# A change to a kernel

A Trainium2 kernel in Tile. Each change is traced through the code before it is run; then its result is given, and at the end why.

## The inputs

From the reference program:

~~~python
D_MODEL = 1024
BATCH = 1
SEQ = 256
DEPTH = 1
N_META = 16
CHUNK = 128
Q_BLOCK = 128
PAD = CHUNK - N_META
D_SSD = 2 * D_MODEL
SSD_HEAD_DIM = 64
H_SSD = D_SSD // SSD_HEAD_DIM
SSD_GROUPS = 4
D_STATE = 128
CONV_K = 4
CONV_DIM = D_SSD + 2 * SSD_GROUPS * D_STATE
H_ATT = 16
ATT_HEAD_DIM = 64
D_ATT = H_ATT * ATT_HEAD_DIM
N_COLS = D_SSD + CONV_DIM + H_SSD + D_ATT + 3 * D_ATT + H_ATT + 2 * D_MODEL
EPS = 1e-6
DEPTH_2 = 2
CONV_CH = 512
N_HEADS = 8
HEAD_DIM = 64
ATTN_CH = N_HEADS * HEAD_DIM
D_MIX = CONV_CH + ATTN_CH
D_IN = 2 * CONV_CH + 3 * ATTN_CH
CONV_K_2 = 31
GRID_W = 64
WIN_R = 8
WIN_C = 16
Q_CB = 16
N_CB = GRID_W // Q_CB
BAND_C = Q_CB + WIN_C
D_FF = 2816
N_EXPERTS = 8
TOP_K = 2
D_FF_EXPERT = 3584
MOE_BLK = 128
N_DENSE = (DEPTH_2 + 1) // 2
N_MOE = DEPTH_2 // 2
D_PLE = 256
LN_EPS = 1e-5
DEEPNORM_ALPHA = (2.0 * DEPTH_2) ** 0.25
DEEPNORM_BETA = (8.0 * DEPTH_2) ** -0.25
_drawn_inputs = setup_inputs
def setup_inputs(seed=0):
    out = dict(first_inputs(seed))
    for name, value in second_inputs(seed + 1).items():
        if name != "x":
            out[name + "_2"] = value
    return out
def setup_inputs(seed=0):
    import zlib
    import numpy as np
    out = dict(_drawn_inputs(seed))
    spreads = {}
    factors = {'b_in_2': 5.729,
     'conv_b_2': 5.953,
     'conv_ln_g_2': 7.331,
     'conv_ln_b_2': 14.11,
     'rpb_2': 64.0,
     'ple_gate_b_2': 25.535,
     'b_out_2': 3.403}
    for name, (base, spread) in spreads.items():
        noise = np.random.default_rng([zlib.crc32(name.encode()), seed]).standard_normal(out[name].shape)
        drawn = base * np.exp(spread * noise) if base else spread * noise
        out[name] = __import__('jax').numpy.asarray(drawn.astype(out[name].dtype))
    for name, factor in factors.items():
        out[name] = (out[name] * factor).astype(out[name].dtype)
    return out
~~~

## The kernel

This version passes the check below. Parts that the changes do not touch are left out, as marked.

~~~python
from contextlib import ExitStack
import numpy as np
import concourse.bass as bass
import concourse.tile as tile
from concourse import mybir
F32 = mybir.dt.float32
F32R = mybir.dt.float32r
BF16 = mybir.dt.bfloat16
I32 = mybir.dt.int32
AF = mybir.ActivationFunctionType
OP = mybir.AluOpType
AX = mybir.AxisListType
PSUM = bass.MemoryType.PSUM
P = 128
D = 1024
NT = 2
KD = 8
META = 16
TALL = META + NT * P
UNIT = 2048
# ... lines 21 to 30 left out
NE = 8
FE = 3584
NJ = FE // 512
def _kt(w):
    k, n = w.shape
# ... lines 36 to 38 left out
def _cols(w):
    return [_flat(_kt(w[:, c:c + 256])) for c in range(0, w.shape[1], 256)]
def _rows(w, width):
    n = UNIT // width
    out = []
    for c in range(0, w.shape[1], width):
        t = _kt(w[:, c:c + width])
        out += [_flat(t[:, k:k + n]) for k in range(0, t.shape[1], n)]
# ... lines 47 to 87 left out
def _stream_moe(w1, w3, w2):
    out = np.empty((NE, 6 * NJ, P, UNIT), np.float32)
    for e in range(NE):
        for j in range(NJ):
# ... lines 92 to 95 left out
def _consts():
    i = np.arange(P)
    ident = np.eye(P)
# ... lines 99 to 105 left out
    return np.concatenate([ident, tri, stri, caus, sgn, iota, less], 1).astype(np.float32)
_, C_TRI, C_STRI, C_CAUS, C_SGN, C_IOTA, C_LESS = 0, 128, 256, 384, 512, 513, 641
# ... lines 108 to 116 left out
def _per_part(v):
    return np.ascontiguousarray(v.reshape(-1, P).T)
def _host(i):
    g = {k: np.asarray(v) for k, v in i.items()}
    a = {}
    w_in = g["w_in"][0]
    a["x"] = g["x"].reshape(NT, P, D)
    a["meta"] = g["meta_tokens"]
    a["ws"] = np.stack(_stream1(w_in, g["w_proj_ssd"][0], g["w_proj_att"][0], g["w_out"][0]))
    a["wdf"] = _flat(_kt(np.concatenate([w_in[:, O_DT:O_DT + 32], w_in[:, O_F:O_F + 16]], 1)))
    a["consts"] = _consts()
    cw = g["conv_w"][0]
    bdf = np.zeros((P, 1), np.float32)
    bdf[:32, 0] = g["dt_bias"][0]
    bdf[32:48, 0] = g["fgate_bias"][0]
    a["cols1"] = np.concatenate(
        [bdf, _per_part(g["conv_b"][0])] + [_per_part(cw[t]) for t in range(4)]
        + [_per_part(g["gate_bias"][0])], 1)
    a["rows1"] = np.concatenate([g["norm_pre"][0], g["ssd_norm"][0], g["norm_post"][0],
                                 g["a_log"][0], g["d_skip"][0]])[None]
    a["ws2"], a["cols2"], a["rows2"], a["rpb"], a["pT"] = [], [], [], [], []
    dr, dc = _rpb_index()
    for l in range(2):
        a["ws2"] += _stream_mix(g["w_in_2"][l], g["w_out_2"][l], g["ple_w_2"][l], g["ple_gate_w_2"][l])
        if l == 0:
            a["ws2"] += _stream_ffn(g["ffn_w1_2"][0], g["ffn_w3_2"][0], g["ffn_w2_2"][0])
        a["cols2"].append(np.concatenate(
            [_per_part(g["b_in_2"][l])] + [_per_part(g["conv_w_2"][l][t]) for t in range(31)]
            + [_per_part(g[n][l]) for n in ("conv_b_2", "conv_ln_g_2", "conv_ln_b_2")], 1))
        a["rows2"].append(np.stack([g[n][l] for n in ("b_out_2", "ln1_g_2", "ln1_b_2", "ple_gate_b_2",
                                                     "ln2_g_2", "ln2_b_2")]))
        t = np.pad(g["rpb_2"][l], ((0, 0), (0, 0), (0, 1)), constant_values=NEG)[:, dr, dc].reshape(4, 2, NT, P, NT * P)
        a["rpb"].append(t.transpose(0, 3, 1, 2, 4).reshape(4, P, 1024))
        a["pT"].append(_kt(np.ascontiguousarray(g["p_2"][l, 0].T)))
    a["ws2"], a["cols2"], a["rows2"], a["rpb"], a["pT"] = (
        np.stack(a[n]) for n in ("ws2", "cols2", "rows2", "rpb", "pT"))
    a["rows_in"] = np.stack([g["ln_in_g_2"], g["ln_in_b_2"]])
    a["wm"] = _stream_moe(g["moe_w1_2"][0], g["moe_w3_2"][0], g["moe_w2_2"][0])
    a["wr"] = np.concatenate([_flat(_kt(g["w_router_2"][0])), _per_part(g["ln2_g_2"][1]), _per_part(g["ln2_b_2"][1])], 1)
    return a
R_PRE, R_SSD, R_POST, R_AL = 0, 1024, 3072, 4096
def _steps(order):
    return [(e, order[:i].count(e)) for i, e in enumerate(order)]
def _moe_order(steps):
# ... lines 161 to 170 stand in the diff
WHOLE = [a + i for a in (0, 52) for i in (1, 2, 3, 4, 15, 16)]
FIXED = [e for e, _ in _moe_order(STEPS)].index(4)
class Unit:
    def __init__(self, raw, parts, width):
        self.raw = raw.rearrange("p (k c) -> p k c", c=width)
        self.parts = [[t.rearrange("p (k c) -> p k c", c=width) for t in p] for p in parts]
        self.n = UNIT // width
    def __call__(self, k, c=slice(None)):
        i, k = divmod(k, self.n // len(self.parts))
        return [t[:, k, c] for t in self.parts[i]]
class Kern:
    def __init__(self, tc, ctx, A, nring=(4, 3)):
        self.tc, self.nc, self.A, self.ctx = tc, tc.nc, A, ctx
        nc = self.nc
        self.dram = ctx.enter_context(tc.tile_pool(name="dram", bufs=1, space=bass.MemoryType.DRAM))
        self.const = ctx.enter_context(tc.tile_pool(name="const", bufs=1))
        self.rawp = ctx.enter_context(tc.tile_pool(name="rawp", bufs=nring[0]))
        self.splp = ctx.enter_context(tc.tile_pool(name="splp", bufs=HALVES * nring[1]))
        self.small = ctx.enter_context(tc.tile_pool(name="small", bufs=2))
        self.ps = ctx.enter_context(tc.tile_pool(name="ps", bufs=1, space=PSUM))
        self.hold = ctx.enter_context(ExitStack())
        self.x1 = self.hold.enter_context(tc.tile_pool(name="hold", bufs=1, side="right")).tile([P, NT, D], F32, name="ha")
        self.raws, self.spls = [self.rawp] * nring[0], [self.splp] * (HALVES * nring[1])
        self.ahead, self.ready = 2, []
        self.srcs = [(A["ws"][i],) for i in range(A["ws"].shape[0])]
        self.srcs += [(A["ws2"][i], i not in WHOLE) for i in range(A["ws2"].shape[0])]
        if "wm" in A:
            self.srcs += [(A["wm"][0, u], e in WIDE) for e, u in _moe_order(STEPS)[:FIXED]]
    def load_ident(self):
        self.cst = self.const.tile([P, N_CONST], F32, name="cst")
        self.nc.scalar.dma_start(self.cst[:, :P], self.A["consts"][:, :P])
        self.ident = self.cst[:, :P]
    def load_consts(self):
        nc, c = self.nc, self.cst
        nc.sync.dma_start(c[:, P:], self.A["consts"][:, P:])
        self.tri = c[:, C_TRI:C_TRI + P]
        self.stri = c[:, C_STRI:C_STRI + P]
        self.sgn = c[:, C_SGN:C_SGN + 1]
        self.ones = self.const.tile([P, P], F32, name="ones")
        nc.gpsimd.memset(self.ones, 1.0)
        self.identb = self.const.tile([P, P], BF16, name="identb")
        nc.vector.tensor_copy(self.identb, self.ident)
        self.nidentb = self.const.tile([P, P], BF16, name="nidentb")
        nc.vector.tensor_scalar(self.nidentb, self.ident, -1.0, None, op0=OP.mult)
# ... lines 215 to 218 left out
    def bank(self, shape, name):
        return self.ps.tile(shape, F32, name=name, bufs=2 if name == "tp" else 3)
    def prepare(self, src, split=True):
        nc = self.nc
        raw = self.next_of(self.raws).tile([P, UNIT], F32, name="raw")
        nc.sync.dma_start(raw, src)
        out, w = [], UNIT // HALVES
        for i in range(HALVES if split else 0):
# ... lines 227 to 229 left out
            x = raw[:, w * i:w * i + w]
            nc.scalar.copy(hi, x)
            nc.vector.tensor_sub(lo, x, hi.bitcast(F32))
            out.append((hi, lo))
        return raw, out
    def next_of(self, pools):
        pools.append(pools.pop(0))
        return pools[-1]
    def rows_unit(self, width):
        while self.srcs and len(self.ready) <= self.ahead:
            self.ready.append(self.prepare(*self.srcs.pop(0)))
        return Unit(*self.ready.pop(0), width)
    def cols_unit(self):
        return self.rows_unit(256)
# ... lines 244 to 248 left out
    def f_out(self, out, w, c, x, t0, t1):
        n = w.n
        for k in range(n):
# ... lines 252 to 254 left out
            else:
                self.nc.tensor.matmul(out, w.raw[:, k, c:c + P], x[2][:, k, t0:t1], start=k == 0, stop=k == n - 1)
    def t_out(self, outs, w, k0, x, t0, kall):
        n = w.n
        for tb in range(NT):
            for k in range(n):
                kk = k0 + k
                s = slice(t0 + tb * P, t0 + (tb + 1) * P)
                self.mm3(outs[tb], x[0][:, kk, s], x[1][:, kk, s], *w(k),
                         kk == 0, kk == kall - 1)
    def t_jobs(self, jobs, x, t0=0):
        for tb in range(NT):
            s = slice(t0 + tb * P, t0 + (tb + 1) * P)
            for outs, w, ks in jobs:
                for k, kk, start, stop in ks:
                    if w.parts:
                        self.mm3(outs[tb], x[0][:, kk, s], x[1][:, kk, s], *w(k), start, stop)
                    else:
                        self.nc.tensor.matmul(outs[tb], x[2][:, kk, s], w.raw[:, k], start=start, stop=stop)
# ... lines 274 to 276 left out
    def rstd(self, v, n=P):
        nc = self.nc
        y, t, p = (self.small.tile([P, 2], F32, name="rs_" + c)[:n, :v.shape[1]] for c in "ytp")
        nc.vector.tensor_scalar(y.bitcast(I32), v.bitcast(I32), -0.5, 1597463007.0,
                                op0=OP.mult, op1=OP.add)
        def vyy():
            if v.shape[1] == 1:
# ... lines 284 to 295 left out
    def row(self, pool, src, off, n, name, bufs=None, eng=None):
# ... lines 297 to 300 left out
    def all_rows(self, src, r0, n, c0, width):
        w = src.shape[1]
# ... lines 303 to 310 left out
    def first_block(self):
        tc, nc, A = self.tc, self.nc, self.A
        with ExitStack() as ctx:
            ph = ctx.enter_context(tc.tile_pool(name="b1", bufs=1))
            u = (ph.tile([P, KD, TALL], F32R, name="uhi"), ph.tile([P, KD, TALL], F32R, name="ulo"))
            self.cols1 = ph.tile([P, 137], F32, name="cols1")
            with tc.tile_pool(name="dts", bufs=1, side="right") as rp:
                wdf = rp.tile([P, KD * 48], F32, name="wdf")
# ... lines 319 to 323 left out
            with tc.tile_pool(name="ssd", bufs=1, side="right") as sp:
                af = self.x1.rearrange("p a b -> p (a b)").rearrange("p (k t) -> p k t", t=NT * P)
                with tc.tile_pool(name="att", bufs=1) as ap:
# ... lines 327 to 333 left out
                p1 = yp.tile([P, KD, NT * P], F32, name="p1")
# ... lines 335 to 347 left out
            with tc.tile_pool(name="mrg", bufs=1, side="right") as mp:
# ... lines 349 to 356 left out
    def b1_norm(self, u, others):
        tc, nc, A = self.tc, self.nc, self.A
        with tc.tile_pool(name="nrm", bufs=1, side="right") as pool:
            xs = []
            self.load_ident()
            xm = pool.tile([META, D], F32, name="xm")
            for tb in range(NT):
                x = pool.tile([P, D], F32, name=f"x{tb}")
                nc.sync.dma_start(x, A["x"][tb])
                xs.append((x, P, META + tb * P))
                if tb == 0:
                    g = self.row(pool, A["rows1"], R_PRE, D, "gpre", eng=nc.sync)
                    nc.sync.dma_start(xm, A["meta"])
                    xs.append((xm, META, 0))
            others()
            self.load_consts()
            for x, n, c0 in xs:
# ... lines 374 to 376 left out
                for h in range(2):
                    tp = self.bank([P, 4, P], "tp")
                    for k in range(4):
                        nc.tensor.transpose(tp[:, k, :n], xn[:, (4 * h + k) * P:(4 * h + k + 1) * P],
                                            self.ident[:n, :n])
                    self.split(u[0][:, 4 * h:4 * h + 4, c0:c0 + n], u[1][:, 4 * h:4 * h + 4, c0:c0 + n],
                               tp[:, :, :n])
    def b1_dt(self, sc, rp, u, raw, al):
# ... lines 385 to 391 left out
        with tc.tile_pool(name="dt", bufs=1, side="right") as pool:
            hi = pool.tile([P, KD, N], F32R, name="wdfh")
            lo = pool.tile([P, KD, N], F32R, name="wdfl")
            self.split(hi, lo, raw.rearrange("p (k c) -> p k c", c=N))
            acc = self.bank([P, TALL], "acc")[:N]
            for k in range(KD):
                self.mm3(acc, hi[:, k], lo[:, k], u[0][:, k], u[1][:, k], k == 0, k == KD - 1)
# ... lines 399 to 418 left out
            for c, (a, b) in enumerate(cks):
                nc.tensor.transpose(tp[:b - a, c, :], x[:, a:b], self.ident[:N, :N])
# ... lines 421 to 425 left out
        sm = self.bank([P, 8, 32], "sm")
# ... lines 427 to 472 left out
        for src, dst, n, ck in ((nckn, self.rnck, 16, cks),
                                (acs[:, 1:], self.racs, 32, ((0, P), (P, 2 * P)))):
            tp = self.bank([P, TALL], "tp")
            for c, (a, b) in enumerate(ck):
                nc.tensor.transpose(tp[:n, a:b], src[:b - a, c], self.ident[:b - a, :b - a])
# ... lines 478 to 480 left out
    def conv_tile(self, sp, ps, m, out):
        nc, c = self.nc, self.cols1
        w = [c[:, 25 + 24 * t + m:26 + 24 * t + m] for t in range(4)]
        acc = sp.tile([P, TALL], F32, name="cacc", bufs=2)
        nc.scalar.activation(acc, ps, AF.Identity, bias=c[:, 1 + m:2 + m], scale=w[3])
        for d in (1, 2, 3):
            nc.vector.scalar_tensor_tensor(acc[:, d:], ps[:, :TALL - d], w[3 - d], acc[:, d:],
                                           op0=OP.mult, op1=OP.add)
        th = sp.tile([P, TALL], F32, name="cth", bufs=1)
        nc.scalar.activation(th, acc, AF.Tanh, scale=0.5)
        nc.vector.scalar_tensor_tensor(out, th, 1.0, acc, op0=OP.add, op1=OP.mult)
    def b1_xbc(self, sp, g, u):
# ... lines 493 to 501 left out
        tp = self.bank([P, 4, P], "tp")
        nc.tensor.transpose(tp[:META, 0, :], bc[:, 0, :META], self.ident)
        nc.tensor.transpose(tp[:, 1, :], bc[:, 0, META:META + P], self.ident)
# ... lines 505 to 507 left out
        for j in range(4):
# ... lines 509 to 514 left out
            xf.append(x)
        xt = sp.tile([P, 3, 512], F32, name="xt", bufs=2)
        for c, (a, b) in enumerate(cks):
            n = b - a
            tp = self.bank([P, 4, P], "tp")
            for j in range(4):
                nc.tensor.transpose(tp[:n, j, :], xf[j][:, a:b], self.ident)
            nc.scalar.copy(xt[:n, c], tp[:n].rearrange("p a b -> p (a b)"))
        return bc, bt, xt
    def b1_z(self, sp, g, u):
        nc = self.nc
        zw = sp.tile([P, NT, 512], F32, name="zw", bufs=2)
        zp = [self.bank([P, 512], "acc") for _ in range(NT)]
        for k0 in (0, 4):
            w = self.rows_unit(512)
            self.t_out(zp, w, k0, u, META, KD)
# ... lines 531 to 534 left out
    def b1_ssd(self, sp, g, parts, zw, y):
# ... lines 536 to 539 left out
        hs = slice(8 * g, 8 * g + 8)
        def hb(t, n=P):
            return t[:n, hs][:, :, None].to_broadcast([n, 8, 64])
# ... lines 543 to 556 left out
        for c in (1, 2):
# ... lines 558 to 585 left out
            for j in range(4):
                nc.tensor.transpose(tp[:, j], yt[:, j * P:(j + 1) * P], self.ident)
            tt = slice((c - 1) * P, c * P)
            self.split(y[0][:, 4 * g:4 * g + 4, tt], y[1][:, 4 * g:4 * g + 4, tt], tp)
    def b1_qkv(self, ap, g, u):
# ... lines 591 to 599 left out
        for dst, t0 in ((q, META), (k, 0), (v, 0)):
            w = self.cols_unit()
            for j in range(2):
                acc = self.bank([P, TALL], "acc")[:, t0:]
                self.f_out(acc, w, j * P, u, t0, TALL)
                if dst is q:
                    for e in range(2):
                        r = slice(64 * e, 64 * e + 64)
                        nc.scalar.activation(q[r, j, e], acc[r], AF.Copy, scale=-0.125)
                else:
                    nc.scalar.copy(dst[:, j], acc)
        for c, (s0, s1) in enumerate(cks):
            n = s1 - s0
            tp = self.bank([P, 2, P], "tp")
            for j in range(2):
                nc.tensor.transpose(tp[:n, j, :], v[:, j, s0:s1], self.ident)
# ... lines 616 to 623 left out
    def b1_att(self, ap, g, q, k, vt, z, a):
        nc = self.nc
        last = None
        for hd in range(5):
            if hd < 4:
                new = self.b1_logits(ap, g, hd, q, k)
            if last:
# ... lines 631 to 636 left out
                for tb, L in enumerate(last):
                    nc.tensor.transpose(tpm[:, tb], L[:, :META], self.ident)
                    nc.tensor.transpose(tpx[:, tb], L[:, META:META + P], self.ident)
                    if tb:
                        nc.tensor.transpose(tpx[:, 2], L[:, META + P:], self.ident)
# ... lines 642 to 652 left out
    def b1_logits(self, ap, g, hd, q, k):
# ... lines 654 to 660 left out
        for tb in range(NT):
# ... lines 662 to 673 left out
            out.append(L)
        return out
    def b1_merge(self, mp, yp, u, y, af, p1):
# ... lines 677 to 680 left out
        mhi = mp.tile([P, KD, T], F32R, name="mhi")
        mlo = mp.tile([P, KD, T], F32R, name="mlo")
        for m in range(KD):
            w = self.rows_unit(P)
# ... lines 685 to 688 left out
        for j in range(4):
# ... lines 690 to 692 left out
            for e in range(2):
# ... lines 694 to 698 left out
                nc.scalar.activation(mhi[:, m], t, AF.Copy, scale=0.5)
                nc.vector.scalar_tensor_tensor(mlo[:, m], t, 0.5, mhi[:, m].bitcast(F32),
                                               op0=OP.mult, op1=OP.subtract)
        outs = [[self.ps.tile([P, 512], F32, name="sm" if c * tb else "acc", bufs=3) for tb in range(NT)]
# ... lines 703 to 709 left out
        for some in ([(0, 0)], [(0, 4), (1, 0), (1, 4)]):
            self.t_jobs([(outs[c], self.rows_unit(512), [(k, k0 + k, k0 + k == 0, k0 + k == KD - 1) for k in range(4)])
                         for c, k0 in some], (mhi, mlo))
        for tb in range(NT):
            for c in range(2):
                cc = slice(512 * c, 512 * c + 512)
                nc.scalar.activation(scr, outs[c][tb], AF.Square, accum_out=ss[:, tb, c:c + 1])
                nc.vector.tensor_mul(self.x1[:, tb, cc], outs[c][tb], gp[:, cc])
# ... lines 718 to 750 left out
    def to_f(self, h, tb, hT):
        for q in range(2):
            tp = self.bank([P, 4, P], "tp")
            for k in range(4):
                self.nc.tensor.transpose(tp[:, k], h[:, (4 * q + k) * P:(4 * q + k + 1) * P], self.ident)
# ... lines 756 to 760 left out
    def second_block(self, hT, out):
# ... lines 762 to 764 left out
        wr = keep.tile([P, KD * (NE + 2)], F32, name="wr")
        nc.scalar.dma_start(wr, self.A["wr"])
        self.gb = wr[:, KD * NE:]
        self.wr = tuple(keep.tile([P, KD, NE], F32R, name=n) for n in ("wrh", "wrl"))
        for l in range(2):
            if l:
                self.split(*self.wr, wr[:, :KD * NE].rearrange("p (k e) -> p k e", e=NE))
# ... lines 772 to 784 left out
    def ple_prod(self, l):
        phi, plo = self.p
        self.pw = self.hp.tile([P, NT, D], F32, name="pw")
        w = self.rows_unit(D)
# ... lines 789 to 798 left out
        else:
            self.pb = [self.row(self.hp, self.A["rows2"], (6 * l + 3) * D + 512 * c, 512, n)
                       for c, n in enumerate(("pT", "phi"))]
    def transposed(self):
        return tuple(self.hp.tile([P, KD, NT * P], F32 if n == "hh" else F32R, name=n) for n in ("hhi", "hlo", "hh"))
    def mix(self, l, h, hT, h1):
# ... lines 805 to 807 left out
        with ExitStack() as ctx:
            mp = ctx.enter_context(tc.tile_pool(name="mix", bufs=1, side="right"))
# ... lines 810 to 838 left out
            def logits(hd):
                Ls.append(self.nb_logits(mp, hd, q, k, A["rpb"][l]))
# ... lines 841 to 858 left out
            vp = [self.bank([P, 512], "acc") for _ in range(NT)]
            for k0 in (0, 4):
                w = self.rows_unit(512)
                self.t_out(vp, w, k0, hT, 0, KD)
            for tb in range(NT):
                nc.scalar.copy(v[:, tb], vp[tb])
            cat = (mp.tile([P, KD, T], F32R, name="cathi"), mp.tile([P, KD, T], F32R, name="catlo"))
# ... lines 866 to 869 left out
            for t in range(31):
                for m in range(4):
                    w = cl[:, 20 + m + 4 * t:21 + m + 4 * t]
                    if t == 0:
                        nc.scalar.activation(cv[:, m], u[:, m, 0:T], AF.Copy, scale=w)
# ... lines 875 to 883 left out
            for tb in range(NT):
                tp = self.bank([P, 4, P], "sm")
                for m in range(4):
                    nc.tensor.transpose(tp[:, m], cv[:, m, tb * P:tb * P + P], self.ident)
                self.layer_norm(tp.rearrange("p a b -> p (a b)"), cn[:, tb], None, None, n=512)
            for m in range(4):
                tp = self.bank([P, T], "sm")
                for tb in range(NT):
                    nc.tensor.transpose(tp[:, tb * P:tb * P + P], cn[:, tb, m * P:m * P + P], self.ident)
# ... lines 893 to 897 left out
                nc.scalar.activation(cat[0][:, m], s, AF.Copy, scale=0.5)
                nc.vector.scalar_tensor_tensor(cat[1][:, m], s, 0.5, cat[0][:, m].bitcast(F32),
                                               op0=OP.mult, op1=OP.subtract)
            outs = [[self.ps.tile([P, 512], F32, name="sm" if c * tb else "acc", bufs=3) for tb in range(NT)]
                    for c in range(2)]
            for k0 in (4, 0):
                self.t_jobs([(outs[c], self.rows_unit(512), [(k, k0 + k, k0 + k == 4, k0 + k == 3) for k in range(4)])
                             for c in range(2)], cat)
            nT = self.transposed()
            with tc.high_priority():
                for tb in range(NT):
                    for c in range(2):
                        cc = slice(512 * c, 512 * c + 512)
                        nc.vector.tensor_add(r[:, tb, cc], r[:, tb, cc], outs[c][tb])
# ... lines 912 to 914 left out
    def nb_logits(self, mp, hd, q, k, rpb):
# ... lines 916 to 922 left out
        for tb in range(NT):
# ... lines 924 to 933 left out
            nc.scalar.activation(L, L, AF.Copy, scale=sm)
            out.append(L)
        return out
    def nb_out(self, mp, hd, L, v, cl, cat):
# ... lines 938 to 943 left out
        tp = self.bank([P, 2, T], "tp")
        for tb in range(NT):
            for c in range(2):
                nc.tensor.transpose(tp[:, c, tb * P:tb * P + P], L[tb][:, c * P:c * P + P], self.ident)
# ... lines 948 to 956 left out
    def ple(self, h, hT, r, pb, pgs):
        nc, A = self.nc, self.A
        for c in range(2):
            outs = [self.bank([P, 512], "acc") for _ in range(NT)]
            self.t_jobs([(outs, self.rows_unit(512), [(k, k0 + k, k0 + k == 0, k0 + k == KD - 1) for k in range(4)])
                         for k0 in (0, 4)], hT)
            cc = slice(512 * c, 512 * c + 512)
            for tb in range(NT):
                t = pgs[:, tb]
                nc.vector.tensor_add(t, outs[tb], pb[c])
# ... lines 967 to 970 left out
    def dense(self, l, h, hT, h2):
        tc, nc, A = self.tc, self.nc, self.A
        T = NT * P
        with ExitStack() as ctx:
# ... lines 975 to 978 left out
            g2 = self.rowk(A["rows2"], (6 * l + 4) * D)
# ... lines 980 to 982 left out
            for j in range(FF // 256):
                w1 = self.cols_unit()
                w3 = self.cols_unit()
                for e in range(2):
# ... lines 987 to 990 left out
                    nc.scalar.activation(s, p1, AF.Silu)
# ... lines 992 to 995 left out
            outs = [[self.ps.tile([P, 512], F32, name="sm" if c * tb else "acc", bufs=3) for tb in range(NT)]
                    for c in range(2)]
            for i, n in ((0, 8), (8, 8), (16, 8), (24, 8), (32, 12)):
                jobs = []
                for j in range(i, i + n, 4):
                    w = self.rows_unit(512)
                    for q in range(4):
                        c, k = divmod(j + q, KF)
                        jobs.append((outs[c], w, [(q, k, k == 0, k == KF - 1)]))
                self.t_jobs(jobs, (ghi, glo))
            nT = self.transposed()
            with tc.high_priority():
                for tb in range(NT):
                    for c in range(2):
                        cc = slice(512 * c, 512 * c + 512)
                        nc.vector.tensor_add(r[:, tb, cc], r[:, tb, cc], outs[c][tb])
                    self.layer_norm(r[:, tb], h2[:, tb], g2, b2)
                    self.to_f(h2[:, tb], tb, nT)
            return nT
    def moe(self, l, h, hT, out):
        tc, nc, A = self.tc, self.nc, self.A
        mm = nc.tensor.matmul
        with ExitStack() as ctx:
            raw2 = ctx.enter_context(tc.tile_pool(name="raw2", bufs=3))
            mp = ctx.enter_context(tc.tile_pool(name="moe", bufs=1))
            self.gat = ctx.enter_context(tc.tile_pool(name="gat", bufs=1))
            self.xgs, self.xns, self.ohs = [], [self.gat] * 2, [self.gat] * 2
# ... lines 1023 to 1030 left out
            with tc.high_priority():
# ... lines 1032 to 1034 left out
                for k in range(KD):
                    self.mm3(lp, wrh[:, k], wrl[:, k], hT[0][:, k], hT[1][:, k], k == 0, k == KD - 1)
# ... lines 1037 to 1039 left out
                for tb in range(NT):
                    nc.tensor.transpose(lq[:, tb], lt[:, tb * P:tb * P + P], self.ident[:NE, :NE])
# ... lines 1042 to 1044 left out
                for tb in range(NT):
# ... lines 1046 to 1053 left out
                    nc.vector.tensor_reduce(sel[:, tb], gt, axis=AX.X, op=OP.add)
# ... lines 1055 to 1067 left out
                nc.vector.tensor_reduce(mx, lg, axis=AX.X, op=OP.max, negate=True)
# ... lines 1069 to 1071 left out
                nc.vector.tensor_reduce(gs, gate, axis=AX.X, op=OP.add)
# ... lines 1073 to 1087 left out
            nc.vector.tensor_reduce(rank, gt, axis=AX.X, op=OP.add)
# ... lines 1089 to 1091 left out
            def choose(dst, src, ind, n):
                nc.vector.tensor_mul(eq[:, :n], ind, src[:, None, :].to_broadcast([P, n, NE]))
                nc.vector.tensor_reduce(dst, eq[:, :n], axis=AX.X, op=OP.add)
# ... lines 1095 to 1106 left out
            nc.vector.tensor_reduce(whof[:, NE + MORE:], ovf, axis=AX.X, op=OP.add)
            order = rt.tile([P, NE + 1], F32, name="order")
            choose(order[:, :NE], ovf[:, :NE], self.less, NE)
            nc.vector.tensor_reduce(order[:, NE:], ovf[:, :NE], axis=AX.X, op=OP.add)
# ... lines 1111 to 1113 left out
            def overflowing(dst, src):
                some = rt.tile([P, NE + 1], F32, name="some", bufs=2)
# ... lines 1116 to 1121 left out
                nc.vector.tensor_reduce(dst[0], each, axis=AX.X, op=OP.add)
# ... lines 1123 to 1125 left out
            posp = mp.tile([P, NT, NE + 1 + MORE], F32, name="posp")
            gatep = mp.tile([P, NT, NE + 1 + MORE], F32, name="gatep")
            for tb in range(NT):
                choose(posp[:, tb, :NE], pos[:, tb], perm, NE)
                choose(gatep[:, tb, :NE], gate[:, tb], perm, NE)
                overflowing((posp[:, tb, NE + 1:], caps), posp[:, tb, :NE])
                overflowing((gatep[:, tb, NE + 1:], None), gatep[:, tb, :NE])
            nc.vector.tensor_scalar(posp[:, :, NE:NE + 1], posp[:, :, 1:2], -128.0, None, op0=OP.add)
            nc.vector.tensor_copy(gatep[:, :, NE:NE + 1], gatep[:, :, 1:2])
            r = h
            self.ple(h, hT, r, self.pb, self.x1[:, :, :512])
            self.t = thi, tlo
            first = self.gather(gate, first, oh)
            rctx2.close()
            self.hctx.close()
            self.hold.close()
            raw4 = ctx.enter_context(tc.tile_pool(name="raw4", bufs=1, side="right"))
            self.raws = [raw4] + self.raws
            self.ahead = 3
            self.mp = ctx.enter_context(tc.tile_pool(name="exp", bufs=1, side="right"))
            self.xgs, self.xns, self.ohs = [], [self.gat] * 2, [self.gat] * 2
            def narrow():
                self.raws = [p for p in self.raws if p is not raw3]
            def widen():
                rctx.close()
                more = ctx.enter_context(tc.tile_pool(name="more", bufs=1, side="right"))
                self.xgs = [more] * 4
                self.xns = [more] * 3 + self.xns
                self.ohs = [more] * 4 + self.ohs
                self.ya = more
            es = [nc.sync.value_load(who[0:1, i:i + 1], min_val=0, max_val=NE - 1) for i in range(1, NE)]
            self.srcs += [(A["wm"][0, u] if e == 0 else self.wsrc(es[e - 1], u), e in WIDE)
                          for e, u in _moe_order(STEPS)[FIXED:]]
            a, b, q = P, P // 2, P // 4
            fin, stats, gb = [], [], []
            def rows():
                for i in range(2):
                    t = self.ya.tile([P, D], F32, name=f"y{5 + i}")
                    for c in range(2):
                        acc = self.bank([P, 4, P], "acc")
                        for k in range(4):
                            at = KD * i + 4 * c + k
                            mm(acc[:, k], self.gb[:, at:at + 1].to_broadcast([P, P]), self.ident, start=True, stop=True)
                        nc.scalar.copy(t[:, 512 * c:512 * c + 512], acc.rearrange("p a b -> p (a b)"))
                    gb.append(t)
                fin.extend(self.ya.tile([P, D], F32, name=n) for n in ("y7", "y8"))
                stats.append(self.mp.tile([P, NT, 2, 6], F32, name="stats"))
            def done(sums):
                self.last_norm(r, sums, fin, stats[0], *gb, out)
            self.passes(posp, gatep, STEPS, r, first, [
                {4: [(4, b)]}, {1: [(1, a), (NE, b)], 5: [(5, b)]},
                {6: [(6, q)], 7: [(7, q)]}, {2: [(2, a)]}, {3: [(3, a)]}], (NE, 4, 5, 6, 7), {2: narrow, 3: widen, len(STEPS) - NJ + 2: rows}, done)
            n = nc.values_load(who[0:1, NE + MORE:], min_val=0, max_val=MORE)
            with ExitStack() as some:
# ... lines 1180 to 1188 stand in the diff
        xs = []
        for c in range(2):
            xs.append(next(sums))
            for tb in range(NT):
                nc.vector.bn_stats(st[:, tb, c], xs[c][tb])
        mv = self.small.tile([P, NT, 2], F32, name="mv2", bufs=1)
        for tb in range(NT):
            nc.vector.bn_aggr(mv[:, tb], st[:, tb].rearrange("p a b -> p (a b)"))
        v = self.small.tile([P, NT], F32, name="lnv2", bufs=1)
        nc.vector.tensor_scalar(v, mv[:, :, 1], LN_EPS, None, op0=OP.add)
        r = self.rstd(v)
        for tb in range(NT):
            mu, rr = mv[:, tb, 0:1], r[:, tb:tb + 1]
            if tb == 0:
                o = out[tb][:, 768:]
                m = self.small.tile([P, 1], F32, name="lnm")
                nc.vector.scalar_tensor_tensor(m, mu, -1.0, rr, op0=OP.mult, op1=OP.mult)
                nc.scalar.activation(o, xs[1][tb][:, 256:], AF.Identity, scale=rr, bias=m)
                nc.vector.tensor_mul(o, o, g[:, 768:])
                nc.vector.tensor_add(o, o, b[:, 768:])
            for c in range(2):
                n = 512 - 256 * (c > tb)
                s = slice(512 * c, 512 * c + n)
                o = out[tb][:, s]
                nc.vector.scalar_tensor_tensor(o, xs[c][tb][:, :n], mu, g[:, s], op0=OP.subtract, op1=OP.mult)
                nc.vector.scalar_tensor_tensor(o, o, rr, b[:, s], op0=OP.mult, op1=OP.add)
                nc.sync.dma_start(dst[tb][:, cc[c]], out[tb][:, cc[c]])
        for tb in range(NT):
            nc.scalar.copy(x[:, tb, cc[1]], xs[1][tb])
    def wsrc(self, e, u):
        return self.A["wm"][bass.ds(e, 1), u].rearrange("a p c -> (a p) c")
    def one_hot(self, pos, group):
        oh = self.gat.tile([P, NT, 2 * P], F32R, name="oh")
        at = 0
        for e, n in sum(group.values(), []):
            for tb in range(NT):
                self.nc.vector.tensor_scalar(oh[:, tb, at:at + n], self.iota[:, :n], pos[:, tb, e:e + 1], None,
                                             op0=OP.is_equal)
            at += n
        return oh
    def gather(self, gate, group, oh):
        nc = self.nc
        mm = nc.tensor.matmul
        blocks = sum(group.values(), [])
        starts = [sum(n for _, n in blocks[:i]) for i in range(len(blocks) + 1)]
        width = starts[-1]
        gsl = self.gat.tile([P, 3], F32, name="gsl", bufs=2)
        xs = [tuple(self.turn_of(self.xgs, [P, KD, P], "xg") for _ in range(2)) if n == P else
              (self.turn_of(self.xns, [P, KD, n], "xn", F32),) for _, n in blocks]
        for k in range(0, KD, 2):
            for i, src in enumerate(self.t):
                acc = self.bank([P, 2, 2 * P], "acc")
                for q in range(2):
                    for tb in range(NT):
                        mm(acc[:, q, :width], src[:, tb, (k + q) * P:(k + q + 1) * P], oh[:, tb, :width],
                           start=tb == 0, stop=tb == 1)
                for (_, n), at, x in zip(blocks, starts, xs):
                    src, dst = acc[:, :, at:at + n], x[i if n == P else 0][:, k:k + 2]
                    if n == P or i == 0:
                        nc.scalar.copy(dst, src)
                    else:
                        nc.vector.tensor_add(dst, dst, src)
        gp = self.bank([P, 3], "sm")
        out = []
        for i, ((e, n), at, x) in enumerate(zip(blocks, starts, xs)):
            tp = self.bank([P, NT, P], "tp")
            for tb in range(NT):
                o = oh[:, tb, at:at + n].bitcast(F32)
                for a in range(0, P, n):
                    mm(tp[a:a + n, tb], o, self.ident, start=True, stop=True)
                    mm(gp[a:a + n, i:i + 1], o, gate[:, tb, e:e + 1], start=tb == 0, stop=tb == 1)
            ohT = self.turn_of(self.ohs, [P, NT, P], "ohT")
            nc.scalar.copy(ohT, tp)
            out.append((e, x, ohT, gsl[:, i:i + 1]))
        nc.vector.tensor_copy(gsl[:, :len(blocks)], gp[:, :len(blocks)])
        return {e: [out.pop(0) for _ in b] for e, b in group.items()}
    def turn_of(self, pools, shape, name, dtype=F32R):
        pool = self.next_of(pools)
        return pool.tile(shape, dtype, name=name, bufs=pools.count(pool))
    def passes(self, pos, gate, steps, r, got, groups, aside=(), events={}, done=None):
        todo, left, ys = None, None, {}
        groups = list(groups)
        for i, step in enumerate(steps + [None]):
            new = None
            if i in events:
                events[i]()
            for e, _ in steps[i:i + (3 if i > 5 else 1)]:
                if e not in got:
                    got.update(self.gather(gate, groups[0], self.one_hot(pos, groups.pop(0))))
# ... lines 1278 to 1284 stand in the diff
                left = None
            if not step:
                break
            if todo:
                e, j, gs = todo
                if j == 0:
                    ys[e] = [self.ya.tile([P, D], F32, name=f"y{7 if b[0] == 4 else b[0]}") if b[0] in aside else
                             [self.bank([P, 512], "sm") for _ in range(2)] for b in got[e]]
                    ys[e] = [[y[:, :512], y[:, 512:]] if b[0] in aside else y for y, b in zip(ys[e], got[e])]
                here = [b[0] in aside for b in got[e]]
                self.down(ys[e], gs, j, here, (0,))
                later()
                self.down(ys[e], gs, j, here, (1,))
                if j == NJ - 1:
                    left = self.scaled(ys[e], got[e])
            else:
                later()
            todo = new
        done(self.last_sums(r, todo, ys, got, aside))
    def last_sums(self, r, todo, ys, got, aside):
        nc = self.nc
        e, j, gs = todo
        here = [b[0] in aside for b in got[e]]
        cc = [slice(512 * i, 512 * i + 512) for i in range(2)]
        def scatter(c, parts):
            for tb in range(NT):
                for i, (_, ohT, t) in enumerate(parts):
                    nc.tensor.matmul(outs[tb], ohT[:, tb], t, start=c == 0 and i == 0, stop=i == len(parts) - 1)
                if c == 0:
                    nc.vector.tensor_add(r[:, tb, cc[0]], r[:, tb, cc[0]], outs[tb])
        self.down(ys[e], gs, j, here, (0,))
        outs = [self.bank([P, 512], "acc") for _ in range(NT)]
        parts = self.scaled(ys[e], got[e], (0,))
        self.down(ys[e], gs, j, here, (1,), {1: lambda: scatter(0, parts)})
        yield [r[:, tb, cc[0]] for tb in range(NT)]
        outs = [self.bank([P, 512], n) for n in ("acc", "sm")]
        for tb in range(NT):
            nc.tensor.matmul(outs[tb], self.ident, r[:, tb, cc[1]], start=True, stop=False)
        with self.tc.high_priority():
# ... lines 1324 to 1373 stand in the diff
            self.mm3(out, x[0][:, kx], x[1][:, kx], *w(k), first and k == 0, last and k == n - 1)
        else:
            s = x[0].shape[-1]
            m = P // s
            h = s * (k % m)
            self.nc.tensor.matmul(out[h:h + s], x[0][:, kx], w.raw[:, k], start=first and k < m,
# ... lines 1380 to 1386 stand in the diff
            for y, g, a in list(zip(outs, gs, aside))[::1 if c == 0 else -1]:
                for k in range(4):
                    self.pair(y[c], g, k, w, k, a or j == 0, a or j == NJ - 1, 4)
                    if k in between:
                        between[k]()
            for y, o, a in zip(ys, outs, aside):
                if not a:
                    continue
                if j == 0:
                    nc.scalar.copy(y[c], o[c])
                else:
                    nc.vector.tensor_add(y[c], y[c], o[c])
    def scaled(self, ys, blocks, halves=(0, 1)):
        nc, mp = self.nc, self.mp
        out = []
        for c in halves:
            for y, (_, _, ohT, gate) in zip(ys, blocks):
                yh = mp.tile([P, 512], F32R, name="yh", bufs=2)
                yl = mp.tile([P, 512], F32R, name="yl", bufs=2)
                nc.scalar.activation(yh, y[c], AF.Copy, scale=gate)
                nc.vector.scalar_tensor_tensor(yl, y[c], gate, yh.bitcast(F32), op0=OP.mult, op1=OP.subtract)
                out += [(c, ohT, yh), (c, ohT, yl)]
        return out
    def scatter(self, parts, r):
        nc = self.nc
        for c in range(2):
            some = [p for p in parts if p[0] == c]
            for tb in range(NT):
                acc = self.bank([P, 512], "acc")
                for i, (_, ohT, t) in enumerate(some):
                    nc.tensor.matmul(acc, ohT[:, tb], t, start=i == 0, stop=i == len(some) - 1)
                cc = slice(512 * c, 512 * c + 512)
                nc.vector.tensor_add(r[:, tb, cc], r[:, tb, cc], acc)
def _program(tc, A, out):
    with ExitStack() as ctx:
        k = Kern(tc, ctx, A)
        k.second_block(k.first_block(), out)
def kernel(**inputs):
    import concourse.bacc as bacc
    from concourse.bass_utils import run_bass_kernel_spmd
    arrays = {k: np.ascontiguousarray(v) for k, v in _host(inputs).items()}
    nc = bacc.Bacc("TRN2", target_bir_lowering=False, num_devices=1, dynamic_dma_scratch_size=SCRATCH)
    aps = {k: nc.dram_tensor(f"in_{k}", v.shape, mybir.dt.from_np(v.dtype), kind="ExternalInput").ap()
           for k, v in arrays.items()}
    out = nc.dram_tensor("out_0", (NT, P, D), F32, kind="ExternalOutput").ap()
# ... lines 1432 to 1435 left out
~~~

## The check

Each version is built for the chip and then run in the instruction-level simulator with its race detector on. The run must end, and the outputs must be finite and agree with the reference within bounds. A version can fail by a data race, a semaphore race, a deadlock, NaN or inf, wrong values, a read of memory that it has not written, or a refusal by the build. The simulator fills memory that was never written with NaN and refuses most reads of bytes that still belong to an earlier tile. Tile gives a tile its slot at its first write; tiles of one tag take their slots in the order in which the code first writes them, while other ready work may be reordered; a deadlock over slots is found when the kernel is built.

## Change 1, to the kernel above

~~~diff
--- before.py
+++ after.py
@@ -161,10 +161,11 @@
     out = []
     for i in range(len(steps) + 1):
         if i < len(steps):
-            out += [(steps[i][0], 6 * steps[i][1] + t) for t in range(4)]
+            out += [(steps[i][0], 6 * steps[i][1] + t) for t in ((0, 2, 1, 3) if steps[i][0] in TURNS else range(4))]
         if i:
             out += [(steps[i - 1][0], 6 * steps[i - 1][1] + t) for t in (4, 5)]
     return out
+TURNS = (0, 1, 4, 5, 6, 7)
 STEPS = _steps((0, 0, 0, 4, 0, 4, 0, 4, 0, 4, 0, 4, 4, 4) + (1, 5, 6) * NJ + (2, 7) * NJ + (3,) * NJ)
 WIDE = (1, 2, 3)
 MORE = 5
@@ -1180,9 +1181,9 @@
                 for i in range(MORE):
                     some.enter_context(tc.If(n > i))
                     e = nc.sync.value_load(who[0:1, NE + i:NE + i + 1], min_val=0, max_val=NE - 1)
-                    steps = _steps((0,) * NJ)
+                    steps = _steps((2,) * NJ)
                     self.srcs, self.ready = [(self.wsrc(e, u),) for _, u in _moe_order(steps)], []
-                    self.passes(posp, gatep, steps, r, {}, [{0: [(NE + 1 + i, a)]}], done=done)
+                    self.passes(posp, gatep, steps, r, {}, [{2: [(NE + 1 + i, a)]}], done=done)
     def last_norm(self, x, sums, out, st, g, b, dst):
         nc = self.nc
         cc = [slice(512 * i, 512 * i + 512) for i in range(2)]
@@ -1278,7 +1279,7 @@
             later = None
             if step:
                 e, j = step
-                out, later = self.hidden([b[1] for b in got[e]])
+                out, later = self.hidden([b[1] for b in got[e]], e in TURNS)
                 new = (e, j, out)
             if left:
                 self.scatter(left, r)
@@ -1324,50 +1325,72 @@
             parts = self.scaled(ys[e], got[e], (1,))
             scatter(1, parts)
         yield outs
-    def hidden(self, xs):
+    def hidden(self, xs, turns):
         nc, mp = self.nc, self.mp
-        hs = [[], []]
-        for i in range(2):
-            accs = [self.bank([P, 512], "acc") for _ in xs]
-            for k0 in (0, 4):
-                w = self.rows_unit(512)
-                for x, acc in list(zip(xs, accs))[::1 if k0 == 0 else -1]:
+        if turns:
+            hs = self.products(xs)
+        else:
+            accs = []
+            for i in range(2):
+                accs.append(self.bank([P, 512], "acc"))
+                for k0 in (0, 4):
+                    w = self.rows_unit(512)
                     for k in range(4):
-                        self.pair(acc, x, k0 + k, w, k, k0 == 0, k0 + 4 == KD, 4)
-                if i == 1 and k0 == 0:
-                    sums = [self.turned(s, 4, x[0].shape[-1]) if len(x) == 1 else None for x, s in zip(xs, hs[0])]
-            for x, acc in zip(xs, accs):
-                if len(x) == 1 or i == 0:
-                    t = mp.tile([P, 512], F32, name="eg", bufs=3)
-                    nc.scalar.activation(t, acc, AF.Copy if len(x) == 1 else AF.Silu)
-                    acc = t
-                hs[i].append(acc)
+                        self.pair(accs[i], xs[0], k0 + k, w, k, k0 == 0, k0 + 4 == KD, 4)
+            hs = [accs]
+        for h in hs:
+            t = mp.tile([P, 512], F32, name="eg", bufs=3)
+            nc.scalar.activation(t, h[0], AF.Copy if len(h) == 1 else AF.Silu)
+            h[0] = t
         out = []
         def later():
-            for x, s, t, g in zip(xs, *hs, sums):
-                if len(x) == 2:
+            for x, h in zip(xs, hs):
+                if len(h) == 2:
+                    nc.vector.tensor_mul(h[0], *h)
+                tp = self.bank([P, 4, P], "tp")
+                for k in range(4):
+                    i = nc.tensor.transpose(tp[:, k], h[0][:, k * P:k * P + P], self.ident)
+                    if k == 0:
+                        self.tc.keep_in_program_order(i)
+                if len(h) == 2:
                     gh, gl = (mp.tile([P, 4, P], F32R, name="egs", bufs=4) for _ in range(2))
-                    nc.vector.tensor_mul(s, s, t)
-                    tp = self.bank([P, 4, P], "tp")
-                    for k in range(4):
-                        t = nc.tensor.transpose(tp[:, k], s[:, k * P:k * P + P], self.ident)
-                        if k == 0:
-                            self.tc.keep_in_program_order(t)
                     self.split(gh, gl, tp)
                     out.append((gh, gl))
                 else:
-                    nc.scalar.activation(g, g, AF.Silu)
-                    nc.vector.tensor_mul(g, g, self.turned(t, 2, x[0].shape[-1]))
-                    out.append((g,))
+                    out.append((self.gated(tp, x[0].shape[-1]),))
         return out, later
-    def turned(self, a, bufs, n):
-        tp = self.bank([P, 4, P], "tp")
-        for k in range(4):
-            i = self.nc.tensor.transpose(tp[:, k], a[:, k * P:k * P + P], self.ident)
-            if k == 0:
-                self.tc.keep_in_program_order(i)
-        g = self.mp.tile([P, 4, n], F32, name=f"g{bufs}", bufs=bufs)
-        self.nc.vector.tensor_reduce(g, tp.rearrange("p k (h s) -> p k s h", s=n), axis=AX.X, op=OP.add)
+    def products(self, xs):
+        hs = [[self.bank([P, 512], "acc") for _ in x] for x in xs]
+        for k0 in (0, 4):
+            ws = [self.rows_unit(512) for _ in range(2)]
+            for x, h in list(zip(xs, hs))[::1 if k0 == 0 else -1]:
+                if len(x) == 2:
+                    for w, acc in zip(ws, h):
+                        for k in range(4):
+                            self.pair(acc, x, k0 + k, w, k, k0 == 0, k0 + 4 == KD, 4)
+                    continue
+                n = x[0].shape[-1]
+                m = P // n // 2
+                for k in range(0, 4, m):
+                    for i, w in enumerate(ws):
+                        for q in range(m):
+                            at = P // 2 * i + n * q
+                            self.nc.tensor.matmul(h[0][at:at + n], x[0][:, k0 + k + q], w.raw[:, k + q],
+                                                  start=k0 + k == 0, stop=k0 + k + m == KD)
+        return hs
+    def gated(self, tp, n):
+        nc = self.nc
+        g = self.mp.tile([P, 4, n], F32, name="g4", bufs=4)
+        if n == 64:
+            s = self.mp.tile([P, 4, n], F32, name="g2", bufs=2)
+            nc.scalar.activation(s, tp[:, :, :n], AF.Silu)
+            nc.vector.tensor_mul(g, s, tp[:, :, n:])
+        else:
+            s = self.mp.tile([P, 8, n], F32, name="g2", bufs=2)
+            nc.vector.tensor_reduce(s, tp.rearrange("p k (b h s) -> p (k b) s h", b=2, s=n), axis=AX.X, op=OP.add)
+            s = s.rearrange("p (k b) s -> p k b s", b=2)
+            nc.scalar.activation(s[:, :, 0], s[:, :, 0], AF.Silu)
+            nc.vector.tensor_mul(g, s[:, :, 0], s[:, :, 1])
         return g
     def pair(self, out, x, kx, w, k, first, last, n):
         if len(x) == 2:
@@ -1380,7 +1403,7 @@
                                   stop=last and k >= n - m)
     def down(self, ys, gs, j, aside, halves=(0, 1), between={}):
         nc = self.nc
-        outs = [[self.ps.tile([P, 512], F32, name=n, bufs=3) for n in ("acc", "sm")] if a else y
+        outs = [[self.ps.tile([P, 512], F32, name=n, bufs=3) for n in ("sm", "acc")] if a else y
                 for y, a in zip(ys, aside)]
         for c in halves:
             w = self.rows_unit(512)
~~~

### Trace

1. Hunks in order.
- `_moe_order`: experts in `TURNS` stream their up units as 0, 2, 1, 3.
- Overflow passes: key 0 becomes key 2, which is outside `TURNS`.
- `passes`: hands `e in TURNS` to `hidden`.
- `hidden`, `products`, `gated`: new use of PSUM tags `acc` (3), `tp` (2) and SBUF tags `eg`, `egs`, `g4`, `g2`; `turned` is removed.
- `down`: aside outputs take `sm` for half 0 and `acc` for half 1.

2. Unit order. The old `hidden` took (i=0,k0=0), (0,4), (1,0), (1,4): units 0,1 are the Silu side, 2,3 the other. `products` takes `ws` = two units per k0: 0 and 2 at k0=0, then 1 and 3 at k0=4. That matches (0, 2, 1, 3). Experts 2, 3 and the overflow key 2 keep `range(4)` and the i-outer loop. Is `TURNS` defined in time? It stands before `FIXED`, the first printed call. `FIXED` still indexes the first unit of expert 4, since positions per step are unchanged. In the overflow pass the sources are 1-tuples, so they are split as before, and the group `{2: ...}` matches `steps`.

3. Block shapes. Expert 1: blocks (1,128) and (NE,64). Experts 4, 5: n=64. Experts 6, 7: n=32. Experts 2, 3: one 128 block each, so `xs[0]` is the whole list. The group `first` of expert 0 is in lines left out. `WIDE` = (1,2,3), so streamed units of expert 0 are not split; `pair` with `len(x) == 2` calls `*w(k)`, which divides by `len(self.parts)`. Expert 0's streamed blocks therefore have `len(x) == 1`.

4. `products`, n=64: m = 128//64//2 = 1. For k=0..3, i=0 writes partitions 0:64, i=1 writes 64:128. `start` holds at k0+k=0 for both; `stop` at k0+k+1=8. Does the second start clear the first group's bits? The Trainium skill, "PSUM — Partial Sum Buffer", says a first matmul clears bits only over the quadrants it writes: 0-1 against 2-3. The groups are independent. All matmuls use K=128, one row tile, so no row-tile collision arises.

5. n=32: m=2, k in {0,2}. `at` = 0, 32 (i=0) and 64, 96 (i=1). At k0=0,k=0 all four start, with x index q and `w.raw[:, q]`. At k=2: indices 2,3. At k0=4,k=2: indices 6,7, stop since 4+2+2=8. Each quadrant sums four of eight K tiles. If expert 0 had a `len(x)==1` block, n=128 would give m=0; `gather` makes n==P blocks 2-tuples, so that case is excluded by `if n == P`.

6. `gated`. After the transpose, `tp[:, k]` columns are the former partitions. n=64: columns :64 are the gate side, 64: the other; `Silu` reads PSUM on ScalarE, `tensor_mul(g, s, tp[:, :, n:])` has one PSUM input. n=32: column = 64b+32h+s, equal to `at` = 64i+32q, and (k b) merges with step 64. Reducing h adds the two partial sums. `g2` is 4×64 or 8×32 floats, 1 KiB either way. For 128 blocks, `tensor_mul(h[0], *h)` reads SBUF `eg` and PSUM `h[1]`, one PSUM input. Values agree.

7. SBUF tags. `eg` needs at most two per step, released in `later()`. `g4` has 4 slots for at most two a step. No growth.

8. `acc` slots, step i of `passes`: `hidden(i)`, optional `scatter`, down half 0 of step i-1, `later()` of step i, down half 1. Narrow blocks release their acc at the `eg` copy. A 128 block holds `h[1]` until `tensor_mul` in `later()`.
Expert 1 step: A0, A1 (wide), A2 (NE) = all three slots. At k0=0 the order is A0, A1, A2; at k0=4 it is A2, A0, A1. All three are live together; anything older must be released first. A0 and A2 release after their activations; A1 after the `tensor_mul`.

9. What holds `acc` before an expert 1 step? The previous iteration ends with down half 1, now on `acc` for aside blocks, released by the copy or add into `y`. That depends only on its own matmuls, which depend on g of an earlier `later()`. No cycle. Between `hidden` and `later()`, down half 0 now uses `sm`. Only `scatter` and `gather` take `acc` there, and `gather` runs before `hidden`. `scatter` at step 14 (left from expert 0, whose j=6 is step 9, down at iteration 10, scatter at 11) does not coincide; expert 4's j=6 is step 13, down at iteration 14, scatter at iteration 15 beside expert 5. At iteration 14, A0 and A2 free after activations. Two free slots suffice for any scatter.

10. `sm` slots. Non-aside `ys` hold two `sm` banks for all seven j; one slot remains, as before. Steps 14-34: expert 1 holds two. Aside blocks per down: one (NE, 5 or 6), so one `sm`. Before the swap that single `sm` was half 1; now it is half 0, released at `tensor_add(y[c], ...)` inside half 0. Handover: expert 1 j=6 is step 32, down at 33, `scaled` releases both banks through `yh`/`yl` (2 slots each). Two blocks × two halves need four `yh`; the third waits for the scatter at iteration 34. Order: c=0 wide, c=0 NE, c=1 wide, c=1 NE. So `sm` half 0 releases at once, half 1 after the scatter's c=0 matmuls. Iteration 34: `hidden(6)` one acc, scatter, then down half 0 of expert 5 takes the third `sm`. The c=1 `yh` needs both tb of c=0, which need acc slots: available. Expert 2's `ys` at iteration 36 find both free.

11. `gather` uses `gp` on `sm` briefly; with two held by an expert, it alternates with the aside tile in the third slot. `gp` is released by the `gsl` copy, which is written before the next down. In write order this matches a single rotating slot: gp, then down half 0. No later instruction is required. If expert 0 carries an aside block NE-like, its count is in omitted lines.

12. Weight rings. `products` needs two units live together. For expert 1, wide matmuls on ws[0], ws[1] come first, then narrow ones on both `raw`s. At k0=4 narrow comes first, alternating both raws. Needed live: two raw, and split parts of ws[0] then ws[1]. `prepare` issues ahead up to `ahead`=3: `ready` holds 4 units, first writes of tiles of one tag in one pool stay in code order. Raw slots: rawp 4 plus raw4, raw2 and others; a raw for ws[1] only waits for an older unit, already consumed. Split slots: 3 units; ws[1]'s split waits for the unit three splits back. Lookahead splits wait on readers written later in code; meanwhile the scheduler takes other ready work on ScalarE and VectorE, since a waiting tile has no slot yet. With `next_of` rotating pools, raw4 (bufs=1) is reused only once a rotation, longer than two units.

13. `keep_in_program_order` on the first transpose: it follows down half 0 and is written before half 1. Its inputs, `eg` and `tensor_mul`, depend on `hidden` only. The removed mid-`hidden` `turned` call takes away a `tp` use and no needed wait. `last_sums` handles expert 3, not aside, so the swap does not touch it.

14. Forecast. No certain fault appears. The riskiest access is expert 1's step holding all three `acc` banks; the swap to `("sm", "acc")` in `down` closes it. A residual slot deadlock through omitted lines stays possible. The version is expected to pass.

Verdict before the run: it passes the check (chance of passing: 77 in 100).

### Result

The version deadlocked.

~~~text
DeadlockException: Deadlock detected!
Tile gsl_14737 (needed by I-14796, InstTensorCopy from kernel.py::1264) is waiting for a slot of tag 'gsl' (without tag= or offset=, a tile's tag is its name) of pool 'gat' (bufs=2); all of that tag's slots are held by gsl_11167, gsl_13204.
Tile sm_14865 (needed by I-14869, InstMatmult from kernel.py::1402) is waiting for a slot of tag 'sm' (without tag= or offset=, a tile's tag is its name) of pool 'ps' (bufs=3); all of that tag's slots are held by sm_13672, sm_13673, sm_14788.
Tile raw_14924 (needed by I-14925, InstDMACopy from kernel.py::225) is waiting for a slot of tag 'raw' (without tag= or offset=, a tile's tag is its name) of pool 'raw4' (bufs=1); all of that tag's slots are held by raw_14820.
If the tiles on a line above must be live at the same time, raise bufs= for their tag or give some of them another tag.
  line 1455, in kernel: with tile.TileContext(nc) as tc:
~~~

## Trying a fix

Line 1264 copies `gp` into `gsl_14737`, while `gsl_11167` and `gsl_13204` fill both slots. Counted in `passes`, this is expert 3's gather at i=47: the other two likely serve {6, 7} and {2}, read until `scaled` at i=49 and i=48. Hence `gp`, likely `sm_14788`, stays in `sm` beside expert 2's `sm_13672` and `sm_13673`. The changed `("sm", "acc")` makes expert 7's half 0 (`sm_14865`, line 1402) need that tag one unit earlier than before. Its weight stays unread, and `raw_14924` waits for `raw4`, held by `raw_14820`; expert 2's `scaled`, after its last down, would release a `gsl`. Trace step 11 missed this later reader. A third `gsl` slot lets `gp` go at once and leaves the swap in place.

~~~diff
--- before.py
+++ after.py
@@ -1234,5 +1234,5 @@
         starts = [sum(n for _, n in blocks[:i]) for i in range(len(blocks) + 1)]
         width = starts[-1]
-        gsl = self.gat.tile([P, 3], F32, name="gsl", bufs=2)
+        gsl = self.gat.tile([P, 3], F32, name="gsl", bufs=3)
         xs = [tuple(self.turn_of(self.xgs, [P, KD, P], "xg") for _ in range(2)) if n == P else
               (self.turn_of(self.xns, [P, KD, n], "xn", F32),) for _, n in blocks]
~~~

At i=47 the third slot back belongs to {1, 5}, last read at i=34; at i=33 it belongs to expert 4, already finished. So every copy at line 1264 can free `gp` without a later expert. The cost is 12 bytes per partition before padding in `gat`, whose spare space rests on left-out lines. Another wait in the `sm` or weight rings may have been hidden, but the counted order shows none. Chance of passing: 82 in 100.

The patched version passed the check.

The run confirms that a third `gsl` slot removes the cycle and that the pool has room; the patched version was not run on a chip. The patch cures the fault for the check, adds no order and keeps the whole change. It gives up one small `gat` slot. It does not show which link closed the cycle, nor whether weights alone would stall it; that part rested on left-out lines. Another tag for `gp` is an untested alternative.

## Why change 1 failed

A slot is free only when its tile's last use, read or write, has finished, and here the reader that frees `gp` writes a `gsl` tile with a wait of its own. Three `gsl` tiles are live at iteration 47, so the printed `bufs=2` is one short.

The weight ring is not the link. Next after half 0 of expert 7's `down` comes `later()` of step 47, whose first transpose carries `keep_in_program_order`. Expert 2's last `down` and `scaled` need that result, so the wait for weights is likely a consequence.

Before the change the same `gsl` wait existed, but half 0 used `acc`. `later()` could run, and expert 2's half 0, once its share of `scaled` had read it, likely released an `sm` (not run separately).

The wait is circular in the code itself.

On a chip. The build stops while the instructions are being ordered, so no program exists and nothing reaches a chip.

The trace in hindsight. Step 11 went wrong: "`gp` is released by the `gsl` copy ... No later instruction is required." It assumed a free `gsl` slot and never counted that tag. The printed `bufs=2`, the lookahead `steps[i:i + (3 if i > 5 else 1)]` and `scale=gate` in `scaled` settle it: gathers inside the main `passes` call fall at iterations 3, 12, 14, 33 and 47.

Step 10 stopped at iteration 36 and never visited 47. Its "down half 0 of expert 5 takes the third `sm`" is also false: the `gp` of the gather at iteration 33 holds that slot until expert 5's `scaled` at iteration 34 frees a `gsl` tile, so half 0 has to use a bank that expert 1's `scaled` gave up. Step 13 said the first transpose "follows down half 0" but checked only its inputs, not whether half 0 could obtain `sm`. Step 14 credited the swap with closing the `acc` risk and missed the `sm` cycle that it opens.

Step 9 miscounted: expert 0's j=6 is step 10, its `down` is at iteration 11 and its scatter at 12. The trace named no second fault, and the patched version passed without showing one.

To carry over. When a change moves a PSUM tag earlier in a loop, list every holder of that tag at each prefetch or handover iteration. Follow each holder's release to the destination tile, whose own `bufs` may make it wait on later code.
